# A change to a kernel

A Trainium2 kernel in raw Bass. Each change is traced through the code before it is run; then its result is given, and at the end why.

## The inputs

From the reference program:

~~~python
D_MODEL = 1024
BATCH = 1
SEQ = 1024
DEPTH = 1
HEAD_DIM = 64
N_HEADS_DIL = 8
N_HEADS_SB = 8
DIL_WIDTH = N_HEADS_DIL * HEAD_DIM
SB_WIDTH = N_HEADS_SB * HEAD_DIM
DIL_PATTERNS = ((128, 1), (512, 4), (2048, 16))
BLOCK = 128
ROPE_THETA = 500000.0
ROPE_DIM = HEAD_DIM // 4
N_MEM = 256
N_HEADS_MEM = 4
MEM_HEAD_DIM = 128
MEM_WIDTH = N_HEADS_MEM * MEM_HEAD_DIM
D_FF = -(-(8 * D_MODEL) // (3 * 256)) * 256
IN_COLS = 3 * DIL_WIDTH + 3 * SB_WIDTH + 2 * D_MODEL
RMS_EPS = 1e-6
MAX_POS_OFFSET = 1024
kernel_name = "hybrid_dilated_stickbreak_gated_block"
_drawn_inputs = setup_inputs
def setup_inputs(seed: int = 0) -> dict:
    key = jax.random.key(seed)
    ks = jax.random.split(key, 20)
    def w(k, shape):
        return jax.random.normal(k, shape, jnp.float32) * (shape[-2] ** -0.5)
    def gain(k, shape):
        return 1.0 + 0.01 * jax.random.normal(k, shape, jnp.float32)
    x = jax.random.normal(ks[0], (BATCH, SEQ, D_MODEL), jnp.float32)
    mem = jax.random.normal(ks[1], (BATCH, N_MEM, D_MODEL), jnp.float32)
    offs = jax.random.randint(ks[2], (BATCH, 1), 0, MAX_POS_OFFSET, dtype=jnp.int32)
    positions = offs + jnp.arange(SEQ, dtype=jnp.int32)[None, :]
    return {
        "x": x,
        "mem": mem,
        "positions": positions,
        "g_mix": gain(ks[3], (DEPTH, D_MODEL)),
        "w_in": w(ks[4], (DEPTH, D_MODEL, IN_COLS)),
        "w_up_a": w(ks[5], (DEPTH, DIL_WIDTH, D_MODEL)),
        "w_up_b": w(ks[6], (DEPTH, SB_WIDTH, D_MODEL)),
        "w_out": w(ks[7], (DEPTH, D_MODEL, D_MODEL)),
        "g_mem_q": gain(ks[8], (DEPTH, D_MODEL)),
        "g_mem_kv": gain(ks[9], (DEPTH, D_MODEL)),
        "w_q_mem": w(ks[10], (DEPTH, D_MODEL, MEM_WIDTH)),
        "w_kv_mem": w(ks[11], (DEPTH, D_MODEL, 2 * MEM_WIDTH)),
        "w_o_mem": w(ks[12], (DEPTH, MEM_WIDTH, D_MODEL)),
        "g_ffn": gain(ks[13], (DEPTH, D_MODEL)),
        "w_ffn_gate": w(ks[14], (DEPTH, D_MODEL, D_FF)),
        "w_ffn_up": w(ks[15], (DEPTH, D_MODEL, D_FF)),
        "w_ffn_down": w(ks[16], (DEPTH, D_FF, D_MODEL)),
        "g_final": gain(ks[17], (D_MODEL,)),
    }
def setup_inputs(seed=0):
    import zlib
    import numpy as np
    out = dict(_drawn_inputs(seed))
    spreads = {}
    factors = {'g_mix': 8.0, 'g_mem_q': 8.0, 'g_mem_kv': 8.0, 'g_ffn': 7.79, 'g_final': 5.751}
    for name, (base, spread) in spreads.items():
        noise = np.random.default_rng([zlib.crc32(name.encode()), seed]).standard_normal(out[name].shape)
        drawn = base * np.exp(spread * noise) if base else spread * noise
        out[name] = __import__('jax').numpy.asarray(drawn.astype(out[name].dtype))
    for name, factor in factors.items():
        out[name] = (out[name] * factor).astype(out[name].dtype)
    return out
~~~

## The kernel

This version passes the check below. Parts that the changes do not touch are left out, as marked.

~~~python
from contextlib import ExitStack
import concourse.bass as bass
from concourse import mybir
ALU = mybir.AluOpType
ACT = mybir.ActivationFunctionType
F32 = mybir.dt.float32
F32R = mybir.dt.float32r
I32 = mybir.dt.int32
AX_X = mybir.AxisListType.X
P = 128
T = 1024
D = 1024
KT = D // P
HALF = 512
NB = T // P
HD = 64
PAIRS = 4
NM = 256
# ... lines 19 to 23 left out
TINY = -1.0e30
NEG_MAX = -3.0e38
TILES_IN = 10
N_TILES = PAIRS * TILES_IN + KT + KT + MH + 2 * MH + KT // 2 + 6 * FPAIRS
G_MIX, G_MEMQ, G_MEMKV, G_FFN, G_FINAL = (KT * n for n in range(5))
UNITS = 32
ORDER = ([(h, b) for b in range(NB) for h in range(2)]
# ... lines 31 to 36 stand in the diff
        self.units = {n: 2 * k for k, n in enumerate(names)}
        self.tile = {n: k for k, n in enumerate(names)}
        self.fill = [[] for _ in range(SLOTS)]
        self.end = {}
        todo = [(n, half, p) for n in names for half in range(2) for p in range(3)]
        assert len(passes) == SLOTS and sum(passes) == len(todo)
        for s in range(SLOTS):
# ... lines 44 to 47 left out
            for n, at in transposes.items():
                if s in (at, at + 1):
                    self.fill[s].append((n, s - at, None))
                    self.end[(n, s - at)] = s
        self.after = {"dve": [[] for _ in range(SLOTS + 3)], "act": [[] for _ in range(SLOTS + 3)]}
# ... lines 53 to 67 left out
        for (n, half), s in self.end.items():
            if n[0] == "T":
# ... lines 70 to 85 left out
def blk(n, size=P):
    return slice(n * size, (n + 1) * size)
def build(nc, xT, memT, positions, gains, weights, ident_d, rope_d, bias_d, mask_d, outT):
    with ExitStack() as ctx:
        gates_d = nc.dram_tensor("gates_scratch", [2 * KT, P, T], F32, kind="Internal").ap()
        kv_d = nc.dram_tensor("memory_kv_scratch", [4, P, T], F32, kind="Internal").ap()
        o_d = nc.dram_tensor("o_scratch", [KT, P, T], F32, kind="Internal").ap()
# ... lines 93 to 107 left out
        stat = keep("stat", [P, 4, 4], F32)
# ... lines 109 to 148 left out
        ps = ctx.enter_context(nc.psum_tensor("ps", [P, 8, HALF], F32))
        ps_rows = ps[:, 2:4, :].rearrange("p b n -> p (b n)")
# ... lines 151 to 156 left out
        act_step, dve_step = sem("act_step"), sem("dve_step")
# ... lines 158 to 165 left out
        logits_full, logits_free = sem("logits_full"), sem("logits_free")
        max_ready, exp_ready, pA_ready, pB_ready = sem("max_ready"), sem("exp_ready"), sem("pA_ready"), sem("pB_ready")
        mask_ready, soft_ready, arg_ready = sem("mask_ready"), sem("soft_ready"), sem("arg_ready")
# ... lines 169 to 205 left out
        def apart(eng):
            eng.nop(nofuse=True)
        HU = NB // 2
# ... lines 209 to 255 left out
        def _(pe):
            def passes(bank, units, mv_hi, mv_lo, which, ks, first, last, wait=None):
                n = 0
                total = len(which) * len(ks)
                for p in which:
                    w = w_lo if p == 2 else w_hi
                    mv = mv_lo if p == 1 else mv_hi
                    for k in ks:
# ... lines 264 to 267 left out
                        ins = pe.matmul(bank, w[:, b, c:c + P], mv(k), start=(first and n == 0),
# ... lines 269 to 280 left out
            def mean(number, halves=range(2)):
                pe.wait_ge(summed, number)
                for half in halves:
                    pe.matmul(ps[:, 6 + half, :], mean_w[:], rms[:, blk(half, HALF)], start=True,
                              stop=True).then_inc(mean_full, 1)
            pe.wait_ge(mg_lo_s, KT)
            for t in range(2 * MH):
                begin_tile(t + 1)
                if t == 1:
                    pe.wait_ge(msq, 1)
                    pe.wait_ge(summed, 1)
                    for k in range(KT):
                        ins = pe.matmul(ps[:, 7, 0:NM], mean_w[:], mem_sq[:, k, :], start=(k == 0), stop=(k == KT - 1))
                    ins.then_inc(mmean, 1)
                if t == MH:
                    pe.wait_ge(mrms, 1)
                    pe.wait_ge(ident_in, 16)
                    for mt in range(2):
                        ins = pe.transpose(ps[:, 1, blk(mt)], mem_r[:, blk(mt)], ident[:])
                    ins.then_inc(r_col_full, 1)
                if t == MH + 2:
# ... lines 302 to 304 left out
                    for half in range(2):
                        pe.matmul(ps[:, half, :], mean_w[:], rms[:, blk(half, HALF)], start=True, stop=True
                                  ).then_inc(bank_full, 1)
                if t < MH:
                    lead, last = passes(ps[:, 2 + t, 0:NM], lambda k: (t % 2, k * P), lambda k: mg_hi[:, k, :],
                                        lambda k: mg_lo[:, k, :], (0, 1, 2), range(KT), True, True)
                    last.then_inc(kv_full, 1)
                else:
                    first = t % 2 == 0
                    for mt in range(2):
                        item = MH + (t - MH) // 2 * 2 + mt
                        n = 0
                        for a, w in ((mg_hi, w_hi), (mg_lo, w_hi), (mg_hi, w_lo)):
                            for k in range(KT // 2):
                                last = pe.matmul(ps[:, 2 + item % 6, 0:NM], a[:, k + (0 if first else KT // 2), blk(mt)],
                                                 w[:, t % 2, blk(k, NM)], start=(first and n == 0),
                                                 stop=(not first and n == 3 * KT // 2 - 1))
                                if mt == 0 and n == 0:
                                    lead = last
                                n += 1
                        if not first:
                            last.then_inc(kv_full, 1)
                lead.then_inc(w_begun, 1)
            pe.wait_ge(nlo_ready, KT)
            def unit_pass(tile_number, buffer, half, p, banks_read):
# ... lines 330 to 333 left out
                lead, last = product(ps[:, half, :], buffer, half, (p,))
                if p == 0 and half == 0:
                    lead.then_inc(w_begun, 1)
                if p == 2:
                    last.then_inc(bank_full, 1)
            def v_transposes(half, number, v_read):
                if number is not None:
                    pe.wait_ge(vt_lo_s, number)
                pe.wait_ge(bank_free, v_read)
                for n in range(4):
                    ins = pe.transpose(ps[:, 5, blk(n)], raw[:, 2, blk(half * 4 + n)], ident[:])
                ins.then_inc(vt_full, 1)
# ... lines 346 to 373 stand in the diff
                    else:
                        pe.wait_ge(pB_ready, i * 16 + (u - 15))
                    if u:
                        pe.wait_ge(pt_lo_s, base + u)
                    if u == NB:
                        pe.wait_ge(vt_lo_s, i * 4 + 4)
                    for kb in range(ORDER[u][1] + 1):
                        ins = pe.transpose(ps_t[:, blk(kb)], rows[:, u % 4, blk(kb)], ident[:])
                    ins.then_inc(pt_full, 1)
                def attend(u):
                    hd, qb = ORDER[u]
                    v = v_of["AB"[u // 16]]
# ... lines 386 to 389 left out
                    pe.wait_ge(pt_lo_s, base + (u + 1))
                    if u >= 2:
                        pe.wait_ge(o_sum_s, base + (u - 1))
                    for kb in range(qb + 1):
                        ins = pe.matmul(ps[:, 6 + u % 2, 0:2 * P], v[:, kb, hd, :, :].rearrange("p a d -> p (a d)"),
# ... lines 395 to 401 stand in the diff
                    if 0 <= s - LAG < UNITS:
                        transposes(s - LAG)
                    for name, half, p in plan.fill[s]:
                        if p is None:
                            v_transposes(half, i * 4 + (SPLIT_NUMBER[name] + half - 1),
# ... lines 407 to 418 left out
            with pe.Fori(0, PAIRS - 1) as i:
                round_(i, ROUND)
            round_(PAIRS - 1, LAST)
            pe.wait_ge(o_lo_s, KT // 2)
            pe.wait_ge(bank_free, B_GATED)
            with pe.Fori(0, KT // 2) as i:
                for b in range(2):
                    begin_tile(i * 2 + (W_GATED + b + 1))
                    for c in range(4):
# ... lines 428 to 432 left out
                        lead, last = passes(
                            ps[:, n % 4, :], lambda k: (b, k * P), lambda k: n_hi[:, k, blk(half, HALF)],
                            lambda k: n_lo[:, k, blk(half, HALF)], (0, 1, 2), range(4 * m, 4 * m + 4), True, True)
                        if c == 0:
                            lead.then_inc(w_begun, 1)
                        last.then_inc(bank_full, 1)
            with pe.Fori(0, KT // 2) as i:
                for b in range(2):
                    begin_tile(i * 2 + (W_OUT + b + 1))
                    for half in range(2):
                        n = 2 * b + half
                        pe.wait_ge(bank_free, i * 4 + (B_OUT + n - 3))
                        if n == 0:
                            lead, last = product(ps[:, n, :], b, half, (0, 2, 1), m_hi, m_lo,
                                                 ((m_hi_s, 2 * KT - 2), (m_lo_s, 2 * KT - 2)))
                        else:
                            pe.wait_ge(m_lo_s, 2 * KT)
                            lead, last = product(ps[:, n, :], b, half, hi=m_hi, lo=m_lo)
                        if half == 0:
                            lead.then_inc(w_begun, 1)
                        last.then_inc(bank_full, 1)
            def q_pass(t, half, which, wait=None):
# ... lines 455 to 459 left out
                lead, last = product(ps[:, half, :], t % 2, half, which, wait=wait)
                if p == 0 and half == 0:
                    lead.then_inc(w_begun, 1)
                if len(which) == 3 or p == 2:
                    last.then_inc(bank_full, 1)
# ... lines 465 to 470 left out
            for s in range(MU + 3):
                if s < MU:
                    hd, qp = divmod(s, HU)
                    if qp == 0:
                        pe.wait_ge(qm_lo_s, hd + 1)
                    if s >= 2:
                        pe.wait_ge(mp_exp, s - 1)
                    for j in range(2):
                        for n, (a, b) in enumerate(((qm_hi, 0), (qm_hi, 1), (qm_lo, 0))):
                            ins = pe.matmul(ps[:, 2 + s % 2, blk(j, NM)], a[:, hd, blk(2 * qp + j)], km[:, b, hd, :],
                                            start=(n == 0), stop=(n == 2))
                    ins.then_inc(ms_full, 1)
                u = s - 2
                if 0 <= u < MU:
# ... lines 485 to 487 left out
                    for j in range(2):
                        for mt in range(2):
                            ins = pe.transpose(ps[:, 4 + u % 2, blk(2 * mt + j)], p_m[:, u % 3, j, blk(mt)], ident[:])
                    ins.then_inc(mt_full, 1)
                u = s - 3
                if 0 <= u < MU:
                    hd = u // HU
# ... lines 495 to 500 left out
                    for a, b in ((0, pm_hi), (0, pm_lo), (1, pm_hi)):
                        for mt in range(2):
                            ins = pe.matmul(ps[:, 6 + u % 2, 0:2 * P], vm[:, a, mt, blk(hd)], b[:, u % 2, mt, :],
# ... lines 504 to 510 left out
            with pe.Fori(0, KT // 4) as i:
                for b in range(2):
                    begin_tile(i * 2 + (W_OM + b + 1))
                    for c in range(4):
                        n = 4 * b + c
                        pe.wait_ge(bank_free, i * 8 + (B_OM + n - 3))
                        lead, last = passes(
# ... lines 518 to 523 left out
            def wide(b, start, ring_at, wait=None):
                for half in range(2):
                    pe.wait_ge(bank_free, start + (half - 3))
                    if wait and half == 0:
                        lead, last = product(ps[:, ring_at + half, :], b, half, (0, 2, 1), wait=wait)
                    else:
                        lead, last = product(ps[:, ring_at + half, :], b, half)
# ... lines 531 to 533 left out
            def down(tile, buffer, start, ring_at):
                for n in range(KT):
# ... lines 536 to 538 left out
                    for half in range(2):
                        c = 2 * n + half
                        pe.wait_ge(bank_free, start + (c - 3))
                        lead, last = passes(
# ... lines 543 to 577 left out
            for c in range(2 * KT):
                if c < 4:
                    _, last = last_down(c, (1,), True)
                else:
# ... lines 582 to 584 left out
                    lead, last = last_down(c, range(2), True)
                    if c == 4:
                        lead.then_inc(w_begun, 1)
                last.then_inc(bank_full, 1)
# ... lines 589 to 592 left out
        def _(act):
            steps = [0]
            def step(ins):
                steps[0] += 1
                ins.then_inc(act_step, 1)
                act.wait_ge(act_step, steps[0])
# ... lines 599 to 602 left out
            def factors(number):
# ... lines 604 to 608 left out
                act.activation(rms[:], rms[:], ACT.Exp, scale=-0.5).then_inc(rms_ready, 1)
            def kv_hi(t):
                if t < MH:
                    act.wait_ge(k_f_ready, t + 1)
                    act.activation(km_out[:, 0, t, :], k_f[:], ACT.Copy).then_inc(kv_hi_s, 1)
                else:
# ... lines 615 to 617 left out
                    act.activation(vm_out[:, 0, mt, blk(pair, NM)], ps[:, 2 + t % 6, 0:NM], ACT.Copy,
                                   scale=r_col[:, mt:mt + 1]).then_inc(kv_hi_s, 1)
            act.wait_ge(mem_in, 16)
            act.wait_ge(const_in, 32)
            for k in range(KT):
                act.activation(mg_hi[:, k, :], mem_f[:, k, :], ACT.Copy, scale=gain[:, G_MEMKV + k:G_MEMKV + k + 1]
                               ).then_inc(mg_hi_s, 1)
            act.activation(mem_sq[:], mem_f[:], ACT.Square).then_inc(msq, 1)
            for k in range(KT):
                act.wait_ge(tile_in[k], 16)
                act.activation(n_hi[:, k, :], x_f[:, k, :], ACT.Copy, scale=gain[:, G_MIX + k:G_MIX + k + 1]
# ... lines 629 to 632 left out
                if k == 3:
                    act.wait_ge(mrms_raw, 1)
                    step(act.activation(mem_r[:], mem_r[:], ACT.Ln))
                    act.activation(mem_r[:], mem_r[:], ACT.Exp, scale=-0.5).then_inc(mrms, 1)
# ... lines 637 to 653 left out
            def swap_dma(n, src):
                for head in (0, HD):
# ... lines 656 to 658 left out
            def round_hi(name):
                m, which = name[1], name[0]
                act.activation(qk[m][0 if which == "Q" else 2][:], raw[:, RAW[name], :], ACT.Copy).then_inc(qk_hi_s, 1)
            def v_hi(m, half, number):
                act.wait_ge(vt_full, number)
                act.activation(v_of[m][:, blk(half, 4), :, 0, :],
                               ps[:, 5, :].rearrange("p (n h d) -> p n h d", n=4, h=2), ACT.Copy
                               ).then_inc(vt_hi_s, 1)
            for n, name in enumerate(("QA", "KA")):
                act.wait_ge(bank_free, B_MIX + 2 * n + 2)
                swap_dma(n, n)
                act.wait_ge(rope_done, n + 1)
                round_hi(name)
            for half in range(2):
                v_hi("A", half, half + 1)
# ... lines 674 to 686 stand in the diff
                        if u >= 2:
                            act.wait_ge(o_sum_s, base + (u - 1))
                        act.activation(o_low[:, u % 2, :], ps[HD:P, 6 + u % 2, 0:P], ACT.Copy).then_inc(o_low_s, 1)
                    u = s - LAG
                    if 0 <= u < UNITS:
                        width = (ORDER[u][1] + 1) * P
# ... lines 693 to 720 stand in the diff
                            v_hi(name[1], rest[0], i * 4 + (SPLIT_NUMBER[name] + rest[0]))
                        elif what == "swap":
                            act.wait_ge(bank_free, bank + (unit + 2))
                            if name == "KA":
                                act.wait_ge(rope_done, i * 2 + 3)
# ... lines 726 to 738 left out
                    if 0 <= u < UNITS:
                        store_o(i, u)
                    if plan is LAST and s in LOAD_O:
                        act.wait_ge(bank_full, B_GATED)
                        for b in range(4):
                            act.wait_ge(o_out[b], 16 + 16 * (UNITS // 4 * i + UNITS // 8))
# ... lines 745 to 748 left out
            def round_o(k):
                act.wait_ge(tile_in[k], 32)
                act.activation(n_hi[:, k, :], n_lo[:, k, :].bitcast(F32), ACT.Copy).then_inc(o_hi_s, 1)
            def store_o(i, u):
                hd, qb = ORDER[u]
                act.wait_ge(o_sum_s, i * UNITS + (u + 1))
                dst = o_d[bass.ds(i + 4 * (u // 16), 1), hd * HD:(hd + 1) * HD, blk(qb)].rearrange("o p n -> p (o n)")
                act.dma_start(dst, o_of(u)).then_inc(o_out[u % 4], 16)
            STEPS_ACT = steps[0]
            act.wait_ge(bias_in, 32)
            act.wait_ge(ident_in, 16)
            act.activation(mask_r[:], mask_B[:], ACT.Copy).then_inc(mask_ready, 1)
            act.activation(ident_r[:], ident[:], ACT.Copy).then_inc(mask_ready, 1)
# ... lines 762 to 768 stand in the diff
                                  ).then_inc(g_in[b], 16)
            for b in range(4):
                act.wait_ge(o_out[b], PAIRS * UNITS // 4 * 16 + 16)
            for b in range(2):
                act.wait_ge(gate_out[b], PAIRS * 2 * 16 + 16)
# ... lines 774 to 781 left out
            def gated(i, more):
                for b in range(2):
# ... lines 784 to 786 left out
                    for half in range(2):
                        act.wait_ge(y_ready, i * 4 + (2 * b + half + 1))
                        apart(act)
                        act.activation(m_hi[:, bass.ds(i * 2 + b, 1), blk(half, HALF)].rearrange("p o n -> p (o n)"),
                                       y_a[:, 2 * b + half, :], ACT.Copy).then_inc(m_hi_s, 1)
# ... lines 792 to 801 left out
            def next_operand(j, number, g, banks):
# ... lines 803 to 806 left out
                apart(act)
                act.activation(nj, hj, ACT.Copy, scale=gj).then_inc(nhi_ready, 1)
                act.wait_ge(summed, number + (KT + 1))
                apart(act)
# ... lines 811 to 819 left out
            def q_round(t):
                act.wait_ge(bank_free, B_QM + 2 * t + 2)
                act.activation(qm_hi[:, t, :], q_t[:], ACT.Copy).then_inc(qm_hi_s, 1)
            q_round(0)
            for s in range(MU + 4):
                if s < MU:
                    act.wait_ge(mx_ready, s + 1)
                    for j in range(2):
                        c = 2 * (s % 2) + j
                        ins = act.activation(p_m[:, s % 3, j, :], ps[:, 2 + s % 2, blk(j, NM)], ACT.Exp,
                                             scale=P ** -0.5, bias=stat[:, 1, c:c + 1], accum_out=stat[:, 2, c:c + 1])
                    ins.then_inc(mp_exp, 1)
# ... lines 832 to 839 left out
                if 0 <= u < MU:
                    hd, qp = divmod(u, HU)
                    act.wait_ge(mav_full, u + 1)
                    act.activation(qm_hi[:, hd, blk(qp, 2 * P)], ps[:, 6 + u % 2, 0:2 * P], ACT.Copy).then_inc(om_hi, 1)
# ... lines 844 to 850 left out
            def hidden(f, gate_out_of_psum, number):
# ... lines 852 to 854 left out
                act.activation(a_hi[:, f, :], u_f[:, f, :], ACT.Copy).then_inc(a_hi_s, 1)
# ... lines 856 to 884 left out
        def _(dve):
            steps = [0]
# ... lines 887 to 932 left out
            for k in range(KT):
                dve.wait_ge(nhi_ready, k + 1)
                dve.scalar_tensor_tensor(n_lo[:, k, :], x_f[:, k, :], gain[:, G_MIX + k:G_MIX + k + 1],
                                         n_hi[:, k, :].bitcast(F32), ALU.mult, ALU.subtract).then_inc(nlo_ready, 1)
# ... lines 937 to 939 left out
                dve.tensor_tensor(rms[:], rms[:], sq0[:, k % 2, :], ALU.add).then_inc(summed, 1)
                if k == 2:
                    dve.wait_ge(mmean, 1)
                    dve.tensor_scalar(mem_r[:], ps[:, 7, 0:NM], EPS, None, ALU.add).then_inc(mrms_raw, 1)
# ... lines 944 to 946 left out
            for mt in range(2):
                ins = dve.tensor_copy(r_col[:, mt:mt + 1], ps[:, 1, mt * P:mt * P + 1])
            ins.then_inc(r_col_ready, 1)
# ... lines 950 to 952 left out
            dve.tensor_scalar(rnd[:, 0, :], ang[:], rope_c[:, 1:2], None, ALU.mult).then_inc(ang_ready, 1)
            dve.tensor_scalar(rnd[:, 1, :], rnd[:, 1, :], -1.0, pi / 2, ALU.mult, ALU.add).then_inc(ang_ready, 1)
# ... lines 955 to 957 left out
            for half in range(2):
                dve.tensor_scalar(rms[:, blk(half, HALF)], ps[:, half, :], EPS, None, ALU.add).then_inc(bank_free, 1)
# ... lines 960 to 968 left out
            def read_out(name, half, bank_unit):
                dve.wait_ge(bank_full, bank_unit + 1)
                dve.tensor_tensor(raw[:, RAW[name], blk(half, HALF)], ps[:, half, :], rms[:, blk(half, HALF)],
                                  ALU.mult).then_inc(bank_free, 1)
            def lo_part(name, number, filled):
# ... lines 974 to 976 left out
                dve.tensor_tensor(dst[:], raw[:, RAW[name], :], hi[:].bitcast(F32), ALU.subtract).then_inc(qk_lo_s, 1)
            def rope(src, swapped, follow, parts=range(3)):
                x = raw[:, src, :]
                if 0 in parts:
                    dve.wait_ge(swap_in[src], swapped)
                    follow(dve.tensor_tensor(swap[:], swap[:], sin_t[:], ALU.mult))
                if 1 in parts:
                    follow(dve.tensor_tensor(x, x, cos_t[:], ALU.mult))
                if 2 in parts:
                    dve.tensor_tensor(x, x, swap[:], ALU.add).then_inc(rope_done, 1)
            def v_lo(m, half, number):
                v = v_of[m]
                dve.wait_ge(vt_hi_s, number)
                dve.tensor_tensor(v[:, blk(half, 4), :, 1, :],
                                  ps[:, 5, :].rearrange("p (n h d) -> p n h d", n=4, h=2),
                                  v[:, blk(half, 4), :, 0, :].bitcast(F32), ALU.subtract).then_inc(vt_lo_s, 1)
# ... lines 993 to 1004 left out
            def o_rest(k):
                dve.wait_ge(o_hi_s, k + 1)
                dve.tensor_tensor(n_lo[:, k, :], n_lo[:, k, :].bitcast(F32), n_hi[:, k, :].bitcast(F32),
                                  ALU.subtract).then_inc(o_lo_s, 1)
            def round_(i, plan, links):
                base = i * UNITS
                bank = i * BANKS_ROUND + B_ROUND
                local = [0]
                def link(ins):
# ... lines 1014 to 1035 stand in the diff
                        o = o_low[:, u % 2, :]
                        link(dve.tensor_tensor(o, ps[0:HD, 6 + u % 2, 0:P], o, ALU.add))
                        dve.wait_ge(o_out[u % 4], i * (UNITS // 4 * 16) + (u // 4 + 1) * 16)
                        dve.tensor_tensor(o_of(u), o, ps[0:HD, 6 + u % 2, P:2 * P], ALU.add).then_inc(o_sum_s, 1)
                    u = s - LAG
                    if 0 <= u < UNITS:
                        width = (ORDER[u][1] + 1) * P
                        dve.wait_ge(pt_hi_s, base + (u + 1))
# ... lines 1044 to 1064 stand in the diff
                            v_lo(name[1], rest[0], i * 4 + (SPLIT_NUMBER[name] + rest[0]))
                        elif what == "rope":
                            rope(RAW[name], i * 64 + 128, link, rest)
                        elif what == "lo":
                            lo_part(name, i * 4 + SPLIT_NUMBER[name], bank + (unit + 2))
                        elif what == "read":
                            split = {"KB": 1, "QB": 2, "G0": 3, "G1": 4, "G3": 6 if plan is ROUND else None}.get(name)
                            stored = {"KB": 1, "QB": 1, "G2": 2, "QA": 3, "KA": 2,
                                      "G3": 2 if plan is LAST else None}.get(name)
                            if rest[0] == 0 and split:
                                dve.wait_ge(qk_lo_s, i * 4 + split)
                            if rest[0] == 0 and stored:
                                dve.wait_ge(gate_out[RAW[name]], i * 32 + 16 * stored)
                            read_out(name, rest[0], bank + (unit + rest[0]))
# ... lines 1079 to 1085 stand in the diff
            round_(PAIRS - 1, LAST, LINKS - 4)
            steps[0] += PAIRS * LINKS - 4
            for k in range(SLOTS + 1 - min(ROUND_O), KT):
                o_rest(k)
            def column(t, j):
                return t[:, j, :] if isinstance(j, int) else flat(t[:, bass.ds(j, 1), :])
            with dve.Fori(0, KT // 2) as i:
                for b in range(2):
                    j = i * 2 + b
                    dve.wait_ge(g_ready, i * 4 + (2 * b + 2))
                    for c in range(4):
# ... lines 1097 to 1100 left out
                        dve.tensor_tensor((ya, yb)[m], ps[:, n % 4, :], (g_a, g_b)[m][:, b, blk(half, HALF)], ALU.mult
# ... lines 1102 to 1105 left out
                        dve.tensor_tensor(ya, ya, yb, ALU.add).then_inc(y_ready, 1)
                        dve.wait_ge(m_hi_s, i * 4 + (2 * b + half + 1))
                        hi = flat(m_hi[:, bass.ds(j, 1), blk(half, HALF)])
                        lo = flat(m_lo[:, bass.ds(j, 1), blk(half, HALF)])
                        dve.tensor_tensor(lo, ya, hi.bitcast(F32), ALU.subtract).then_inc(m_lo_s, 1)
            def add_product(j, bank, start):
                for half in range(2):
                    dve.wait_ge(bank_full, start + (half + 1))
                    hj = (h[:, j, blk(half, HALF)] if isinstance(j, int)
                          else flat(h[:, bass.ds(j, 1), blk(half, HALF)]))
                    dve.tensor_tensor(hj, ps[:, bank + half, :], hj, ALU.add).then_inc(bank_free, 1)
            def next_operand(j, number, g, start):
# ... lines 1118 to 1120 left out
                dve.scalar_tensor_tensor(column(n_lo, j), column(h, j), gj, column(n_hi, j).bitcast(F32),
                                         ALU.mult, ALU.subtract).then_inc(nlo_ready, 1)
                dve.wait_ge(squared, number + (KT + 1))
                dve.wait_ge(summed, number + (KT + 1))
                dve.tensor_tensor(rms[:], rms[:], sq[:], ALU.add).then_inc(summed, 1)
# ... lines 1126 to 1148 left out
            def q_split(t):
                dve.wait_ge(bank_free, B_QM + 2 * t + 2)
                dve.wait_ge(qm_hi_s, t + 1)
                dve.tensor_tensor(qm_lo[:, t, :], q_t[:], qm_hi[:, t, :].bitcast(F32), ALU.subtract).then_inc(qm_lo_s, 1)
# ... lines 1153 to 1155 left out
            for s in range(MU + 4):
                t = s // HU + 1
                if s < MU:
# ... lines 1159 to 1161 left out
                    dve.tensor_scalar(stat[:, 1, c], stat[:, 0, c], -P ** -0.5, None, ALU.mult).then_inc(mx_ready, 1)
# ... lines 1163 to 1165 left out
                if 0 <= u < MU:
                    c = 2 * (u % 2)
                    dve.wait_ge(mp_exp, u + 1)
                    dve.reciprocal(stat[:, 3, c:c + 2], stat[:, 2, c:c + 2]).then_inc(mr_ready, 1)
                    dve.wait_ge(mr_ready, u + 1)
                    for j in range(2):
                        ins = dve.tensor_scalar(p_m[:, u % 3, j, :], p_m[:, u % 3, j, :], stat[:, 3, c + j:c + j + 1],
                                                None, ALU.mult)
                    ins.then_inc(mp_ready, 1)
# ... lines 1175 to 1180 left out
                if 0 <= u < MU:
                    hd, qp = divmod(u, HU)
# ... lines 1183 to 1246 left out
def weight_stream(np, w_in, w_up_a, w_up_b, w_out, w_q_mem, w_kv_mem, w_o_mem, w_ffn_gate, w_ffn_up, w_ffn_down):
# ... lines 1248 to 1250 left out
    first, second = (tiles(values[n:n + D // 2], NM) for n in (0, D // 2))
# ... lines 1252 to 1267 left out
    def down(pair):
        rows = w_ffn_down[pair * 2 * P:(pair + 1) * 2 * P]
# ... lines 1270 to 1275 left out
def constants(np):
# ... lines 1277 to 1286 left out
    bias = np.where(count > 0, np.log(np.maximum(count, 1)) * HD ** 0.5, TINY).astype(np.float32)
    mask = np.where(np.arange(P)[:, None] > np.arange(P)[None, :], 0.0, TINY).astype(np.float32)
    return ident, rope, bias, mask
def kernel(**inputs):
# ... lines 1291 to 1296 left out
    ident, rope, bias, mask = constants(np)
# ... lines 1298 to 1313 left out
~~~

## The check

Each version is built for the chip and then run in the instruction-level simulator with its race detector on. The run must end, and the outputs must be finite and agree with the reference within bounds. A version can fail by a data race, a semaphore race, a deadlock, NaN or inf, wrong values, a read of memory that it has not written, or a refusal by the build. The simulator fills memory that was never written with NaN and refuses most reads of bytes that still belong to an earlier tile.

## Change 1, to the kernel above

~~~diff
--- before.py
+++ after.py
@@ -31,6 +31,17 @@
          + [(h, b) for b in reversed(range(NB)) for h in range(2)])
 LAG = 3
 SLOTS = UNITS + 4
+def chunk(s):
+    width = (ORDER[s][1] + 1) * P
+    parts = [(c, min(HALF, width - c)) for c in reversed(range(0, width, HALF))]
+    return parts[s % 2] if s % 2 < len(parts) else None
+def completes(s):
+    return 0 <= s < UNITS and (s % 2 == 1) == (ORDER[s][1] >= HALF // P)
+CHUNKS = [s for s in range(UNITS) if chunk(s)]
+READ = {s: 2 * n for n, s in enumerate(CHUNKS)}
+READS = 2 * len(CHUNKS)
+READS_A = READ[16]
+READS_B = READS - READS_A
 class Plan:
     def __init__(self, names, passes, transposes):
         self.names = names
@@ -346,28 +357,30 @@
             def round_(i, plan):
                 base = i * UNITS
                 bank = i * BANKS_ROUND + B_ROUND
-                def logits(u):
-                    m = "AB"[u // 16]
-                    hd, qb = ORDER[u]
+                def logits(s):
+                    m = "AB"[s // 16]
+                    qb = ORDER[s][1]
                     q_hi, q_lo, k_hi, k_lo = qk[m]
-                    if u == 0:
+                    if s == 0:
                         pe.wait_ge(qk_lo_s, i * 4 + 2)
-                    if u == 16:
+                    if s == 16:
                         pe.wait_ge(qk_lo_s, i * 4 + 4)
                         pe.wait_ge(mask_ready, 2)
-                    if u:
-                        pe.wait_ge(logits_free, base + u)
-                    hs = slice(hd * HD, (hd + 1) * HD)
-                    width = (qb + 1) * P
-                    for c in range(0, width, HALF):
-                        w = min(HALF, width - c)
-                        diagonal = m == "B" and c + w == width
-                        for n, (a, b) in enumerate(((q_hi, k_hi), (q_hi, k_lo), (q_lo, k_hi))):
-                            ins = pe.matmul(ps[:, 2 + c // HALF, 0:w], a[hs, blk(qb)], b[hs, c:c + w],
+                    if s:
+                        pe.wait_ge(logits_free, i * READS + READ[s])
+                    c, w = chunk(s)
+                    diagonal = m == "B" and c + w == (qb + 1) * P
+                    for n, (a, b) in enumerate(((q_hi, k_hi), (q_hi, k_lo), (q_lo, k_hi))):
+                        for h in range(2):
+                            hs = slice(h * HD, (h + 1) * HD)
+                            ins = pe.matmul(ps[:, 2 + h, 0:w], a[hs, blk(qb)], b[hs, c:c + w],
                                             start=(n == 0), stop=(n == 2 and not diagonal))
-                        if diagonal:
-                            ins = pe.matmul(ps[:, 2 + c // HALF, w - P:w], ident_r[:], mask_r[:], start=False, stop=True)
-                    ins.then_inc(logits_full, 1)
+                            if n == 2 and not diagonal:
+                                ins.then_inc(logits_full, 1)
+                    if diagonal:
+                        for h in range(2):
+                            pe.matmul(ps[:, 2 + h, w - P:w], ident_r[:], mask_r[:], start=False, stop=True
+                                      ).then_inc(logits_full, 1)
                 def transposes(u):
                     if u < 16:
                         pe.wait_ge(pA_ready, i * 16 + (u + 1))
@@ -395,7 +408,7 @@
                                         pt[:, kb, :, :].rearrange("p a q -> p (a q)"), start=(kb == 0), stop=(kb == qb))
                     ins.then_inc(av_full, 1)
                 for s in range(SLOTS):
-                    if s < UNITS:
+                    if s in READ:
                         logits(s)
                     if 0 <= s - LAG - 1 < UNITS:
                         attend(s - LAG - 1)
@@ -674,13 +687,22 @@
             def round_(i, plan):
                 base = i * UNITS
                 bank = i * BANKS_ROUND + B_ROUND
+                def scaled(s, h):
+                    c, w = chunk(s)
+                    u = s // 2 * 2 + h
+                    act.wait_ge(logits_full, i * READS + (READ[s] + h + 1))
+                    act.activation(rows[:, u % 4, c:c + w], ps[:, 2 + h, 0:w], ACT.Copy, scale=HD ** -0.5
+                                   ).then_inc(logits_free, 1)
+                def weights_of(u):
+                    row = rows[:, u % 4, 0:(ORDER[u][1] + 1) * P]
+                    last = max(s for s in READ if s // 2 == u // 2)
+                    act.wait_ge(arg_ready, i * READS_B + (READ[last] - READS_A + u % 2 + 1))
+                    act.activation(row, row, ACT.Exp).then_inc(pB_ready, 1)
                 for s in range(SLOTS + 2):
-                    u = s
-                    if 16 <= u < UNITS:
-                        width = (ORDER[u][1] + 1) * P
-                        act.wait_ge(logits_full, base + (u + 1))
-                        act.activation(rows[:, u % 4, 0:width], ps_rows[:, 0:width], ACT.Copy, scale=HD ** -0.5
-                                       ).then_inc(logits_free, 1)
+                    if completes(s - 2) and s - 2 >= 16:
+                        weights_of((s - 2) // 2 * 2)
+                    if s >= 16 and s in READ:
+                        scaled(s, 0)
                     u = s - LAG - 2
                     if 0 <= u < UNITS:
                         act.wait_ge(av_full, base + (u + 1))
@@ -693,28 +715,32 @@
                         act.wait_ge(pt_full, base + (u + 1))
                         act.activation(pt[:, 0:width // P, 0, :], ps_t[:, 0:width].rearrange("p (n q) -> p n q", q=P),
                                        ACT.Copy).then_inc(pt_hi_s, 1)
-                    u = s - 2
-                    if 16 <= u < UNITS:
-                        row = rows[:, u % 4, 0:(ORDER[u][1] + 1) * P]
-                        act.wait_ge(arg_ready, i * 16 + (u - 15))
-                        act.activation(row, row, ACT.Exp).then_inc(pB_ready, 1)
-                    u = s
-                    if u < UNITS:
-                        width = (ORDER[u][1] + 1) * P
-                        if u < 16:
-                            row = rows[:, u % 4, 0:width]
+                    if s >= 16 and s in READ:
+                        scaled(s, 1)
+                    if completes(s - 2) and s - 2 >= 16:
+                        weights_of((s - 2) // 2 * 2 + 1)
+                    if s < 16 and completes(s):
+                        act.wait_ge(max_ready, i * 8 + (s // 2 + 1))
+                        for u in (s // 2 * 2, s // 2 * 2 + 1):
+                            row = rows[:, u % 4, 0:(ORDER[u][1] + 1) * P]
                             c = u % 4
-                            act.wait_ge(max_ready, i * 16 + (u + 1))
                             act.activation(row, row, ACT.Exp, scale=HD ** -0.5, bias=stat[:, 1, c:c + 1],
                                            accum_out=stat[:, 2, c:c + 1]).then_inc(exp_ready, 1)
-                        else:
-                            e = e_row[:, u % 2, 0:width]
-                            act.wait_ge(logits_free, base + (u + 1))
-                            act.activation(e, rows[:, u % 4, 0:width], ACT.Abs).then_inc(act_step, 1)
-                            act.wait_ge(act_step, i * 32 + (STEPS_ACT + 2 * (u - 16) + 1))
-                            act.activation(e, e, ACT.Exp, scale=-1.0).then_inc(act_step, 1)
-                            act.wait_ge(act_step, i * 32 + (STEPS_ACT + 2 * (u - 16) + 2))
-                            act.activation(e, e, ACT.Ln, bias=1.0).then_inc(soft_ready, 1)
+                    if s >= 16 and s in READ:
+                        c, w = chunk(s)
+                        e = [e_row[:, h, c:c + w] for h in range(2)]
+                        n = i * (2 * READS_B) + (STEPS_ACT + 2 * (READ[s] - READS_A))
+                        for h in range(2):
+                            act.wait_ge(logits_free, i * READS + (READ[s] + h + 1))
+                            if s >= 18:
+                                act.wait_ge(arg_ready, i * READS_B + (READ[s - 2 + (s - 2 not in READ)] - READS_A + h + 1))
+                            act.activation(e[h], rows[:, (s // 2 * 2 + h) % 4, c:c + w], ACT.Abs).then_inc(act_step, 1)
+                        for h in range(2):
+                            act.wait_ge(act_step, n + (h + 1))
+                            act.activation(e[h], e[h], ACT.Exp, scale=-1.0).then_inc(act_step, 1)
+                        for h in range(2):
+                            act.wait_ge(act_step, n + (h + 3))
+                            act.activation(e[h], e[h], ACT.Ln, bias=1.0).then_inc(soft_ready, 1)
                     for what, name, *rest in plan.after["act"][s]:
                         unit = plan.units.get(name)
                         if what == "v_hi":
@@ -762,7 +788,7 @@
             with act.Fori(0, PAIRS - 1) as i:
                 round_(i, ROUND)
             round_(PAIRS - 1, LAST)
-            steps[0] += PAIRS * 32
+            steps[0] += PAIRS * 2 * READS_B
             def load_gates(j, b):
                 for g, at in ((g_a, 0), (g_b, KT)):
                     act.dma_start(g[:, b, :], gates_d[bass.ds(j + at, 1), :, :].rearrange("o p n -> p (o n)")
@@ -1014,22 +1040,35 @@
                     local[0] += 1
                     ins.then_inc(dve_step, 1)
                     dve.wait_ge(dve_step, i * LINKS + (steps[0] + local[0]))
+                def biased(s, h):
+                    c, w = chunk(s)
+                    u = s // 2 * 2 + h
+                    at = T - (ORDER[s][1] + 1) * P + c
+                    top = stat[:, 0, u % 4:u % 4 + 1]
+                    dve.wait_ge(logits_full, i * READS + (READ[s] + h + 1))
+                    if s % 2:
+                        dve.wait_ge(logits_free, i * READS + (READ[s] - 1 + h))
+                    apart(dve)
+                    dve.tensor_tensor_reduce(
+                        out=rows[:, u % 4, c:c + w], in0=ps[:, 2 + h, 0:w], in1=bias_A[:, at:at + w], scale=1.0,
+                        scalar=top if s % 2 else NEG_MAX, op0=ALU.add, op1=ALU.max, accum_out=top
+                    ).then_inc(logits_free, 1)
+                def remaining(s):
+                    c, w = chunk(s)
+                    for h in range(2):
+                        u = s // 2 * 2 + h
+                        row, e = rows[:, u % 4, c:c + w], e_row[:, h, c:c + w]
+                        carry = stat[:, 2, u % 4:u % 4 + 1]
+                        dve.wait_ge(soft_ready, i * READS_B + (READ[s] - READS_A + h + 1))
+                        link(dve.scalar_tensor_tensor(e, row, 0.0, e, ALU.max, ALU.add))
+                        link(dve.tensor_tensor_scan(e[:, ::-1], e[:, ::-1], e[:, ::-1], carry if s % 2 else 0.0,
+                                                    ALU.add, ALU.bypass))
+                        if not completes(s):
+                            link(dve.tensor_copy(carry, e[:, 0:1]))
+                        dve.tensor_tensor(row, row, e, ALU.subtract).then_inc(arg_ready, 1)
                 for s in range(SLOTS + 2):
-                    u = s
-                    if u < UNITS:
-                        width = (ORDER[u][1] + 1) * P
-                        row = rows[:, u % 4, 0:width]
-                        c = u % 4
-                        if u < 16:
-                            dve.wait_ge(logits_full, base + (u + 1))
-                            apart(dve)
-                            dve.tensor_tensor_reduce(
-                                out=row, in0=ps_rows[:, 0:width], in1=bias_A[:, T - width:T], scale=1.0,
-                                scalar=NEG_MAX, op0=ALU.add, op1=ALU.max, accum_out=stat[:, 0, c:c + 1]
-                            ).then_inc(logits_free, 1)
-                            dve.wait_ge(logits_free, base + (u + 1))
-                            dve.tensor_scalar(stat[:, 1, c:c + 1], stat[:, 0, c:c + 1], -HD ** -0.5, None, ALU.mult
-                                              ).then_inc(max_ready, 1)
+                    if s < 16 and s in READ:
+                        biased(s, 0)
                     u = s - LAG - 2
                     if 0 <= u < UNITS:
                         dve.wait_ge(o_low_s, base + (u + 1))
@@ -1044,21 +1083,23 @@
                         nb = width // P
                         dve.tensor_tensor(pt[:, 0:nb, 1, :], ps_t[:, 0:width].rearrange("p (n q) -> p n q", q=P),
                                           pt[:, 0:nb, 0, :].bitcast(F32), ALU.subtract).then_inc(pt_lo_s, 1)
-                    u = s - 1
-                    if 0 <= u < 16:
-                        width = (ORDER[u][1] + 1) * P
-                        c = u % 4
-                        dve.wait_ge(exp_ready, i * 16 + (u + 1))
-                        link(dve.reciprocal(stat[:, 3, c:c + 1], stat[:, 2, c:c + 1]))
-                        row = rows[:, u % 4, 0:width]
-                        dve.tensor_scalar(row, row, stat[:, 3, c:c + 1], None, ALU.mult).then_inc(pA_ready, 1)
-                    if 16 <= u < UNITS:
-                        width = (ORDER[u][1] + 1) * P
-                        row, e = rows[:, u % 4, 0:width], e_row[:, u % 2, 0:width]
-                        dve.wait_ge(soft_ready, i * 16 + (u - 15))
-                        link(dve.scalar_tensor_tensor(e, row, 0.0, e, ALU.max, ALU.add))
-                        link(dve.tensor_tensor_scan(e[:, ::-1], e[:, ::-1], e[:, ::-1], 0.0, ALU.add, ALU.bypass))
-                        dve.tensor_tensor(row, row, e, ALU.subtract).then_inc(arg_ready, 1)
+                    if s < 16 and s in READ:
+                        biased(s, 1)
+                    if s < 16 and completes(s):
+                        c = s // 2 * 2 % 4
+                        dve.wait_ge(logits_free, i * READS + (READ[s] + 2))
+                        dve.tensor_scalar(stat[:, 1, c:c + 2], stat[:, 0, c:c + 2], -HD ** -0.5, None, ALU.mult
+                                          ).then_inc(max_ready, 1)
+                    if s - 1 < 16 and completes(s - 1):
+                        first = (s - 1) // 2 * 2
+                        c = first % 4
+                        dve.wait_ge(exp_ready, i * 16 + (first + 2))
+                        link(dve.reciprocal(stat[:, 3, c:c + 2], stat[:, 2, c:c + 2]))
+                        for u in (first, first + 1):
+                            row = rows[:, u % 4, 0:(ORDER[u][1] + 1) * P]
+                            dve.tensor_scalar(row, row, stat[:, 3, u % 4:u % 4 + 1], None, ALU.mult).then_inc(pA_ready, 1)
+                    if s - 1 >= 16 and s - 1 in READ:
+                        remaining(s - 1)
                     for what, name, *rest in plan.after["dve"][s]:
                         unit = plan.units.get(name)
                         if what == "v_lo":
@@ -1079,7 +1120,7 @@
                     if plan is LAST and s - 1 in ROUND_O:
                         o_rest(ROUND_O[s - 1])
                 assert local[0] == links
-            LINKS = UNITS + 16 + 2 * 16 + 4
+            LINKS = UNITS + 8 + 2 * READS_B + 8 + 4
             dve.wait_ge(bias_in, 32)
             with dve.Fori(0, PAIRS - 1) as i:
                 round_(i, ROUND, LINKS)
~~~

### Trace

1. The hunks, in order.
 - Helpers: `chunk`, `completes`, `CHUNKS`, `READ`, `READS`, `READS_A`, `READS_B`.
 - PE `logits(s)`: works by chunk for both heads, head h in bank 2+h; two `logits_full` per chunk; waits `logits_free`.
 - PE loop: calls `logits` where `s in READ`.
 - ACT round: `scaled`, `weights_of`, exp for the A half by pairs, softplus by chunk in `e_row[:, h, c:c+w]`; `act_step`, `soft_ready`, `arg_ready`.
 - ACT `steps`: now `PAIRS * 2 * READS_B`.
 - DVE: `biased` (running maximum in `stat[:, 0]`) and `remaining` (scan with a carry in `stat[:, 2]`).
 - DVE loop: maxima and scans by chunk, reciprocals by pair. `LINKS` changes.

2. Chunk table. For s<16 the block is s//2, and from 16 on it is 7-(s-16)//2. Block 4 or above is wide: an even s takes (512, width-512) and an odd s takes (0, 512). A narrow block has one chunk (0, width), at even s only. `CHUNKS` is 0,2,4,6, 8..15, 16..23, 24,26,28,30, which is 24 chunks. READ[8]=8, READ[9]=10, READ[16]=24, READ[22]=36, READ[23]=38, READ[24]=40, READ[30]=46. So `READS`=48, `READS_A`=24 and `READS_B`=24. `completes` holds for 0,2,4,6,9,11,13,15,17,19,21,23,24,26,28,30.

3. PE banks. Does chunk s overwrite a bank still being read? `pe.wait_ge(logits_free, i * READS + READ[s])` asks for both reads of every earlier chunk, so no. Each head has its own row half and its own bank, so the Trainium skill's warning about two row tiles in one bank is kept between heads. Each bank gets `start` at n=0. The diagonal matmul lands at w-P in the right chunk (even s), with `stop=True`. Matmuls complete in program order by the skill's TensorE page, so count READ+h+1 does mean bank 2+h. Closed.

4. `rows` slots. Chunk s=8 writes u=9 (slot 1) one step earlier than before. Is `transposes(5)`, issued on PE in step 8 after `logits(8)`, still reading slot 1? On DVE, `biased(8, 1)` stands after `dve.wait_ge(pt_hi_s, base + (u + 1))` with u=5, and pt_hi follows pt_full 6. `biased(8, 0)` writes slot 0, whose `transposes(4)` was waited for in step 7. On ACT, `scaled(s, 1)` stands after the pt_full wait for u=s-3. At s=24: slot 0 needs transpose 20 (step 23) and slot 1 needs transpose 21 (same step, before). Closed.

5. Running maximum. s=9, h=0: `logits_free` >= 10-1 = 9, the increment of `biased(8, 0)`; h=1: >= 10. The scaling waits for READ+2 = 12. Each same-engine read of a just-written value has a wait. Closed.

6. A-half exp. `max_ready` rises once per pair: 8 a round, and `i * 8 + (s // 2 + 1)` matches. DVE waits `exp_ready` >= first+2, and the reciprocal is linked before its use. Statistic columns come round after two pairs, when the next `max_ready` already follows the older reciprocal. Closed.

7. Step counts. Reciprocals 8, two links per chunk-head 48, carry copies for s=16,18,20,22 with two heads 8, plus UNITS and 4: this equals `UNITS + 8 + 2 * READS_B + 8 + 4`. On ACT, four steps are waited for per chunk (two Abs, two Exp): `n = i*48 + STEPS_ACT + 2*(READ[s]-24)`. Exp waits n+h+1 and Ln is behind n+h+3. `steps[0] += PAIRS * 2 * READS_B` agrees.

8. Hang? u=16: chunks 16 and 17, `remaining(17)` at DVE step 18, `weights_of(16)` at the start of ACT step 19, `transposes(16)` at PE step 19, then ACT's pt_full wait for 16. `weights_of(17)` follows, and `transposes(17)` is at PE step 20. For u=24: `remaining(24)` in step 25, weights in step 26, transpose in step 27. No cycle appears in the printed lines.

9. `e_row` reuse, which is now by column range. Ranges: s=16 512:1024, s=17 0:512, s=18 512:896, s=19 0:512, s=20 512:768, s=21 0:512, s=22 512:640, s=23 0:512, s=24 0:512, s=26 0:384. The guard before the Abs write is `act.wait_ge(arg_ready, i * READS_B + (READ[s - 2 + (s - 2 not in READ)] - READS_A + h + 1))`.
 - s=18 waits for chunk 16, same range: good. s=19 waits for chunk 17: good. The same holds up to s=23, which waits for chunk 21.
 - s=24: s-2=22 is in READ, so the index is 22 and the wait is 36-24+h+1 = 13+h. That releases columns 512:640 only. The last user of 0:512 is chunk 23, whose `arg_ready` numbers are 15 and 16.
 - s=26 waits for chunk 24: good.

10. Does anything else order Abs(24) behind `remaining(23)`? DVE runs `remaining(23)` in step 24, after the o_sum of u=19 and the pt_lo of u=21. ACT in step 24 tests `completes(22)`: 22%2==1 is False while 4>=4 is True, so it is False and `weights_of` is not called. Its wait for chunk 23 (`last`=23, value 15) comes in step 25. `scaled(24, ...)` waits `logits_full` 41 and 42; PE's `logits(24)` waits `logits_free` 40, which ACT itself raised when it copied chunk 23. The o_low wait is o_sum for u=17. pt_full for u=21 is reached through pB_ready 6 and pt_lo of u=20 (DVE step 23). None of these comes after `remaining(23)`. The `plan.after` and fill details are partly left out. What stands in ACT's step 23 or earlier would have to wait for a DVE action after `remaining(23)`, and no printed line does so.

11. The effect. DVE's step 24 reads `e_row[:, h, 0:512]` holding log1p of chunk 23, adds into it and scans it. ACT's Abs writes that same region for chunk 24 once chunk 22 is finished and its rows are copied. `soft_ready` orders DVE after Ln(23) but holds back no later ACT write. The two engines are independent streams, so this is an unordered write against a read and against in-place writes. For h=0 the required 13 is reached before `remaining(23)` begins.

12. The remainder. `carry` is copied and linked before the left chunk reads it. The A half's use of column 2 ended through exp_ready, and chunk 16 uses columns 0 and 1, whose reciprocals (u=12,13) ran in step 14. The reversed scan for the right chunk starts at 0.0, and its e[:, 0:1] is the sum of all keys to the right, the correct seed. The arithmetic looks right.

13. Weighing. The counts, bank reuse, row slots and arithmetic close. One fault stands in every round: at s=24, where wide blocks turn to narrow ones, the guard names chunk 22 instead of 23, so ACT's Abs into `e_row[:, h, 0:512]` is unordered with DVE's work on chunk 23. The forecast is that the race detector reports this SBUF conflict in the first round, before any value comparison.

Verdict before the run: it fails with a data race (chance of passing: 7 in 100).

### Result

The version failed with a data race.

~~~text
RaceCondition: Single-core race (core 0)
READ(e_row) without proper synchronization with prior op WRITE(e_row) which is Activation instruction #217, but this READ is only synchronized with Activation instructions through #215.
Prior Instruction I-5311 : ACT Activation wait:S[arg_ready]>=R[Activation_tmp_5308] out=[dt.float32@e_row_set:[[2048, 128], [1, 512]]] in=[dt.float32@rows_set:[[4096, 128], [1, 512]], 0, 1, 0] func=ActivationFunctionType.Abs  update:S[act_step]++1
Current Instruction I-7697 : DVE TensorScalarPtr wait:S[soft_ready]>=R[DVE_tmp_7694] out=[dt.float32@e_row_set:[[2048, 128], [1, 512]]] in=[dt.float32@rows_set+2048:[[4096, 128], [1, 512]], 0, dt.float32@e_row_set:[[2048, 128], [1, 512]]] op0=AluOpType.max reverse0=False op1=AluOpType.add reverse1=False apply_transpose=False is_tensor_scalar_addr=False is_scalar_tensor_tensor=True is_tensor_tensor_scan=False negate_second_output=False  update:S[dve_step]++1
~~~

## Trying a fix

Step 9 found it. Prior: ACT's Abs for chunk 24, h=0, writes 512 columns at `e_row` offset 0. Current: DVE's `remaining(23)`, h=0, identified by `rows_set+2048`, slot 2 of u=22. The guard must name chunk 23 at s=24 only.

~~~diff
--- before.py
+++ after.py
@@ -734,5 +734,6 @@
                             act.wait_ge(logits_free, i * READS + (READ[s] + h + 1))
                             if s >= 18:
-                                act.wait_ge(arg_ready, i * READS_B + (READ[s - 2 + (s - 2 not in READ)] - READS_A + h + 1))
+                                prior = s - 1 if completes(s) and completes(s - 1) else s - 2
+                                act.wait_ge(arg_ready, i * READS_B + (READ[prior] - READS_A + h + 1))
                             act.activation(e[h], rows[:, (s // 2 * 2 + h) % 4, c:c + w], ACT.Abs).then_inc(act_step, 1)
                         for h in range(2):
~~~

Both `completes` tests hold only at s=24, so its Abs now waits for 15 and 16; other chunks keep their waits. DVE's `remaining(23)` needs o_low of u=19, pt_hi of u=21 and soft_ready of chunk 23, all issued earlier by ACT, so no printed cycle arises. The wait is one DVE step later than its neighbours', and left-out `plan.after` work could expose a deadlock or another fault; that risk looks small. Chance of passing: 85 in 100.

The patched version passed the check.

The patched version passed, which bears out that chunk 23 is the chunk to name; it was not run on a chip. The patch cures the fault: only the wait at s=24 changes, to 15+h, and no further wait is added. It gives up the overlap that was the race, along with any overlap between DVE work queued before that point and ACT work queued after it, and the column chunks stay. The forecast's worry over the left-out `plan.after` work rested on unseen lines; no deadlock appeared.

## Why change 1 failed

The rule is that reused bytes are safe only if the new write is ordered after their last use, by a wait that cannot be met before that use has ended or by other order. Two chunks back is the wrong rule where wide blocks, with two chunks per row, give way to narrow ones.

Before the change, `act.wait_ge(arg_ready, i * 16 + (u - 15))` for u=s-2 stood ahead of the `Abs` of u=s and covered the whole row.

By the Trainium skill's architecture overview, engines run in parallel and unsynchronised access to one memory is a real hazard. A chip could lose chunk 23's values (not run).

The trace in hindsight. The forecast was right, by the reported cause. Step 9 decided it by computing 13+h against 15 and 16, and step 10 then ruled out other orderings. Both hold when recounted.

Step 10 leans partly on the left-out `plan.after` details, and says so. The message confirms that nothing there orders this pair. The pass of the patched version settles, for the simulator only, the row slots, statistic columns, carry and hang questions of steps 3 to 8 and 12. No second fault was named.

To carry over. When a scratch row is split into column chunks, compute for each chunk which earlier chunk last used the same columns and check that the reuse wait, or other order, holds the new write until that use has ended, above all where the number of chunks per row changes (here s=24).
